# A change to a kernel

A Trainium2 kernel in Tile. Each change is traced through the code before it is run; then its result is given, and at the end why.

## The inputs

From the reference program:

~~~python
D_MODEL = 1024
BATCH = 1
SEQ = 512
DEPTH = 2
GRID_W = 64
CTX_LEN = 256
N_HEADS = 8
N_KV_HEADS = 2
HEAD_DIM = 64
Q_GROUP = N_HEADS // N_KV_HEADS
WINDOW = 128
ATTN_BLOCK = 128
ROPE_THETA = 10000.0
D_SSM = D_MODEL // 2
SSM_GROUP = 16
N_SSM_GROUPS = D_SSM // SSM_GROUP
SSM_STATE = 64
N_EXPERT_GROUPS = 4
EXPERTS_PER_GROUP = 8
N_EXPERTS = N_EXPERT_GROUPS * EXPERTS_PER_GROUP
TOP_K = 2
D_EXPERT = D_MODEL // 2
MOE_BLOCK = 128
Q_W = N_HEADS * HEAD_DIM
KV_W = N_KV_HEADS * HEAD_DIM
D_IN = Q_W + 2 * KV_W + D_SSM + 2 * D_MODEL
EPS = 1e-6
NEG_INF = -1e30
F32 = jnp.float32
kernel_name = 'hybrid_s5_swa_hmoe_prefix'
_drawn_inputs = setup_inputs
def setup_inputs(seed: int = 0) -> dict:
    key = jax.random.key(seed)
    ks = iter(jax.random.split(key, 40))
    nrm = lambda shape: jax.random.normal(next(ks), shape, F32)
    L2 = (DEPTH, 2, N_SSM_GROUPS)
    return {
        'x': nrm((BATCH, SEQ, D_MODEL)),
        'c': nrm((BATCH, D_MODEL)),
        'ctx': nrm((BATCH, CTX_LEN, D_MODEL)),
        'c_ctx': nrm((D_MODEL,)),
        'w_mod': nrm((DEPTH, D_MODEL, 6 * D_MODEL)) * (0.5 * D_MODEL ** -0.5),
        'b_mod': nrm((DEPTH, 6 * D_MODEL)) * 0.01,
        'g_norm1': 1.0 + 0.01 * nrm((DEPTH, D_MODEL)),
        'g_norm2': 1.0 + 0.01 * nrm((DEPTH, D_MODEL)),
        'w_in': nrm((DEPTH, D_MODEL, D_IN)) * D_MODEL ** -0.5,
        'attn_sink': 0.1 * nrm((DEPTH, N_HEADS)),
        'ssm_lam_re': -0.5 + 0.01 * nrm(L2 + (SSM_STATE,)),
        'ssm_lam_im': jnp.pi * jnp.arange(SSM_STATE, dtype=F32) + 0.01 * nrm(L2 + (SSM_STATE,)),
        'ssm_log_dt': jax.random.uniform(next(ks), L2, F32, minval=math.log(1e-3), maxval=math.log(1e-1)),
        'ssm_b_re': nrm(L2 + (SSM_STATE, SSM_GROUP)) * (2 * SSM_GROUP) ** -0.5,
        'ssm_b_im': nrm(L2 + (SSM_STATE, SSM_GROUP)) * (2 * SSM_GROUP) ** -0.5,
        'ssm_c_re': nrm(L2 + (SSM_GROUP, SSM_STATE)) * SSM_STATE ** -0.5,
        'ssm_c_im': nrm(L2 + (SSM_GROUP, SSM_STATE)) * SSM_STATE ** -0.5,
        'ssm_d': nrm((DEPTH, D_SSM)),
        'w_glu': nrm((DEPTH, D_SSM, D_SSM)) * D_SSM ** -0.5,
        'w_br_attn': nrm((DEPTH, Q_W, D_MODEL)) * Q_W ** -0.5,
        'w_br_ssm': nrm((DEPTH, D_SSM, D_MODEL)) * D_SSM ** -0.5,
        'w_out': nrm((DEPTH, D_MODEL, D_MODEL)) * D_MODEL ** -0.5,
        'w_router_group': nrm((DEPTH, D_MODEL, N_EXPERT_GROUPS)) * D_MODEL ** -0.5,
        'w_router_expert': nrm((DEPTH, D_MODEL, N_EXPERTS)) * D_MODEL ** -0.5,
        'w_exp_gate': nrm((DEPTH, N_EXPERTS, D_MODEL, D_EXPERT)) * D_MODEL ** -0.5,
        'w_exp_up': nrm((DEPTH, N_EXPERTS, D_MODEL, D_EXPERT)) * D_MODEL ** -0.5,
        'w_exp_down': nrm((DEPTH, N_EXPERTS, D_EXPERT, D_MODEL)) * D_EXPERT ** -0.5,
        'g_final': 1.0 + 0.01 * nrm((D_MODEL,)),
    }
def setup_inputs(seed=0):
    import zlib
    import numpy as np
    out = dict(_drawn_inputs(seed))
    spreads = {}
    factors = {'b_mod': 3.569,
     'g_norm1': 8.0,
     'g_norm2': 4.457,
     'attn_sink': 8.0,
     'ssm_lam_re': 8.0,
     'ssm_lam_im': 3.062,
     'ssm_log_dt': 3.433,
     'ssm_b_re': 3.676,
     'ssm_b_im': 3.594,
     'ssm_c_re': 3.769,
     'ssm_c_im': 4.125,
     'g_final': 6.238}
    for name, (base, spread) in spreads.items():
        noise = np.random.default_rng([zlib.crc32(name.encode()), seed]).standard_normal(out[name].shape)
        drawn = base * np.exp(spread * noise) if base else spread * noise
        out[name] = __import__('jax').numpy.asarray(drawn.astype(out[name].dtype))
    for name, factor in factors.items():
        out[name] = (out[name] * factor).astype(out[name].dtype)
    return out
~~~

## The kernel

This version passes the check below. Parts that the changes do not touch are left out, as marked.

~~~python
import math
from contextlib import ExitStack
import concourse.bass as bass
import concourse.tile as tile
from concourse import mybir
from concourse.bass import ds
F32 = mybir.dt.float32
F32R = mybir.dt.float32r
BF = mybir.dt.bfloat16
I32 = mybir.dt.int32
AF = mybir.ActivationFunctionType
OP = mybir.AluOpType
AX = mybir.AxisListType
ET = mybir.EngineType
D = 1024
S_LAT = 512
S_CTX = 256
NT = 6
DEPTH = 2
DIN = 3328
E_N = 32
DE = 512
CAP = 64
NB_MAX = 24
# ... lines 25 to 86 left out
def dap(ap, off, dims):
    return bass.AP(tensor=ap.tensor, offset=ap.offset + off, ap=[list(x) for x in dims])
N_MAIN, N_MT, N_MW, N_TEMP, N_LOW, N_PRE, N_FB = 24, 8, 6, 8, 7, 3, 4
def weave(*lists):
    items = []
# ... lines 92 to 94 left out
    for _, _, _, f in sorted(items, key=lambda t: t[:3]):
        f()
class K:
    def __init__(self, es, tc, d, dbg=None):
# ... lines 99 to 103 left out
        self.main = ent(tc.tile_pool(name="main", bufs=1))
        self.temp = ent(tc.tile_pool(name="temp", bufs=N_TEMP))
        self.low = ent(tc.tile_pool(name="low", bufs=N_LOW))
        self.sm = ent(tc.tile_pool(name="sm", bufs=1))
        self.dram = ent(tc.tile_pool(name="scr", bufs=1, space=bass.MemoryType.DRAM))
        self.psum = ent(tc.tile_pool(name="ps", bufs=1, space=bass.MemoryType.PSUM))
    def m4(self, shape, name, dt=F32):
        return self.main.tile(shape, dt, tag="m4", name=name, bufs=N_MAIN)
    def mt(self, shape, name, dt=F32):
        return self.main.tile(shape, dt, tag="mt", name=name, bufs=N_MT)
    def mw(self, shape, name, dt=F32):
        return self.main.tile(shape, dt, tag="mw", name=name, bufs=N_MW)
    def t4(self, shape, name, dt=F32):
        return self.temp.tile(shape, dt, tag="t4", name=name)
    def s2k(self, shape, name, dt=F32):
        return self.low.tile(shape, dt, tag="s2k", name=name)
# ... lines 120 to 125 left out
    def dma(self, out, in_):
        return self.nc.sync.dma_start(out, in_)
    def st(self, out, in_):
        return self.nc.scalar.dma_start(out, in_)
    def copy(self, out, in_):
        self.flip ^= 1
        if self.flip:
            return self.nc.vector.tensor_copy(out, in_)
        return self.nc.scalar.activation(out, in_, AF.Copy)
# ... lines 135 to 143 stand in the diff
        hi = self.mw(shape, name + "h", F32R)
        lo = self.mw(shape, name + "l", F32R)
        self.split(raw, hi, lo, eng)
        return hi, lo
    def w3h(self, src, name, eng=None):
        raw = self.s2k([128, 4, 128], name)
        self.dma(raw, src)
        w = self.mw([128, 2, 4, 128], name + "s", F32R)
        self.split(raw, w[:, 0], w[:, 1], eng)
        return w[:, 0], w[:, 1]
    def mm3(self, ps, w, x, start, stop):
        (wh, wl), (xh, xl) = w, x
        mm = self.nc.tensor.matmul
        mm(ps, wh, xh, start=start, stop=False)
        mm(ps, wh, xl, start=False, stop=False)
        mm(ps, wl, xh, start=False, stop=stop)
    def setup(self):
        nc, d = self.nc, self.d
        self.cT = self.const.tile([128, 8, 2], F32, name="cT")
        self.dma(self.cT, d["cc"])
        self.c = self.const.tile([128, C_K], F32, name="ctab")
        self.dma(self.c, d["const"][:, :C_K])
        c2 = self.s2k([128, C_N - C_K], "ctab2")
        self.dma(c2, d["const"][:, C_K:])
# ... lines 168 to 182 left out
        self.ybuf = self.dram.tile([(E_N + NB_MAX) * CAP, D], F32, name="ybuf")
        self.xm = [self.dram.tile([NT * 128, D], F32, name=f"xm{l}") for l in range(DEPTH)]
        self.xo = self.dram.tile([NT * 128, D], F32, name="xo")
    def clear_overflow(self):
        z = self.t4([128, D], "zero")
        self.nc.vector.memset(z, 0.0)
        o = self.ybuf[E_N * CAP:].rearrange("(p a) d -> p a d", p=128)
        self.dma(o, z[:, None, :].to_broadcast([128, NB_MAX * CAP // 128, D]))
    def mod(self, l):
        nc, d = self.nc, self.d
        w = d["w_mod"][l].rearrange("(p k) n -> p k n", k=8)
        md = self.dram.tile([2, 6144], F32, name=f"md{l}")
        rounds = []
        for i in range(3):
            st = {}
            def part(kk, i=i, st=st):
                if kk == 0:
                    st["ps"] = self.s2("psmod")
                for k in (2 * kk, 2 * kk + 1):
                    wt = []
                    for q in range(2):
                        t = self.mw([128, 2, 512], "wm")
                        self.dma(t, w[:, k, (i * 4 + q * 2) * 512:(i * 4 + q * 2 + 2) * 512].rearrange("p (a n) -> p a n", a=2))
                        wt.append(t)
# ... lines 207 to 223 stand in the diff
                    nc.vector.scalar_tensor_tensor(row[p0:p0 + 64], row[p0:p0 + 64], 1.0, gr[p0:p0 + 64],
# ... lines 225 to 236 stand in the diff
        junk = self.s2k([128, D], "junk", BF)
        nc.scalar.activation(junk, xt, AF.Square, accum_out=st[:, 0:1])
        nc.scalar.activation(st[:, 1:2], st[:, 0:1], AF.Sqrt, scale=1.0 / D, bias=self.cst[:, 0:1])
        nc.vector.reciprocal(st[:, 1:2], st[:, 1:2])
        return st[:, 1:2]
# ... lines 242 to 248 stand in the diff
    def norm1_tile(self, T, xt, rows, rs=None):
        nc = self.nc
        h = self.t4([128, D], "h1")
        self.norm_mod(xt, h, *rows[T < 2], rs)
        for hf in range(2):
            ps = self.a1("ph1")
            for k in range(4):
                kk = hf * 4 + k
                nc.tensor.transpose(ps[:, k * 128:k * 128 + 128], h[:, kk * 128:kk * 128 + 128], self.ident)
            pv = ps.rearrange("p (k c) -> p k c", k=4)
            if T < 2:
                cs = slice(T * 128, T * 128 + 128)
                parts = [(self.hc[0][hf][:, :, cs], self.hc[1][hf][:, :, cs], pv)]
            else:
                cs = slice((T - 2) * 128, (T - 1) * 128)
                parts = [(self.hl[0][hf * 2 + a][:, :, cs], self.hl[1][hf * 2 + a][:, :, cs], pv[:, 2 * a:2 * a + 2])
                         for a in range(2)]
            for hi, lo, src in parts:
                self.split(src, hi, lo, nc.vector)
    def xl(self, k):
        return self.hl[0][k // 2][:, k % 2], self.hl[1][k // 2][:, k % 2]
    def xc(self, k):
        return self.hc[0][k // 4][:, k % 4], self.hc[1][k // 4][:, k % 4]
    def win(self, l, c0, name, eng=None):
        return self.w3(self.d["w_in"][l].rearrange("(k p) n -> p k n", p=128)[:, :, c0:c0 + 128], [128, 8, 128], name,
                       eng=eng)
    def gemm(self, w, lat=True, ctx=True, name="pg"):
        wh, wl = w
# ... lines 277 to 310 left out
    def v_tile(self, l):
# ... lines 312 to 317 left out
        for t0, n in ((0, 2), (2, 4)):
            ps = self.a1("pvt")
# ... lines 320 to 336 left out
        self.al = [self.m4([128, 2, 512], "al") for _ in range(2)]
        self.ac = self.m4([128, 4, 256], "ac") if ctx_out else None
    def attn_part(self, T, gh):
# ... lines 340 to 358 left out
        st = self.sm.tile([128, 5, 2, 2], F32, tag="ast", name="ast", bufs=2)
        P = {}
        for g in range(2):
            hg = gh * 2 + g
            q = self.ql[gh][:, g, n * 128:n * 128 + 128] if n >= 0 else self.qc[:, hg, T * 128:T * 128 + 128]
            ps = [self.s2("pS") for _ in range(2)]
            seen = set()
            for (i, j) in runs:
                for kv in range(2):
                    lo = kv * 64
# ... lines 369 to 376 left out
            for kv in range(2):
                hh = kv * 4 + hg
                nc.vector.tensor_reduce(st[:, 0, kv, g:g + 1], ps[kv][:, :ncol], axis=AX.X, op=OP.max, negate=True)
                nc.vector.tensor_scalar(st[:, 1, kv, g:g + 1], st[:, 0, kv, g:g + 1], 0.125, self.nsink[:, hh:hh + 1],
                                        op0=OP.mult, op1=OP.min)
                p = self.t4([128, 640], "P")
                nc.scalar.activation(p[:, :ncol], ps[kv][:, :ncol], AF.Exp, scale=0.125,
                                     bias=st[:, 1, kv, g:g + 1], accum_out=st[:, 2, kv, g:g + 1])
                P[kv, g] = p
        nc.vector.tensor_sub(st[:, 3], st[:, 1], self.nsink.rearrange("p (k g) -> p k g", k=2)[:, :, gh * 2:gh * 2 + 2])
        nc.scalar.activation(st[:, 4], st[:, 3], AF.Exp)
        nc.vector.tensor_add(st[:, 3], st[:, 4], st[:, 2])
        nc.vector.reciprocal(st[:, 3], st[:, 3])
        for kv in range(2):
            for g in range(2):
                nc.vector.tensor_scalar(P[kv, g][:, :ncol], P[kv, g][:, :ncol], st[:, 3, kv, g:g + 1], None, op0=OP.mult)
        po = self.a1("po")
        for i, kt in enumerate(keys):
# ... lines 395 to 399 left out
            PT = self.s2k([128, 512], "PT")
            self.copy(PT, pt)
            for kv in range(2):
                lo = kv * 64
                nc.tensor.matmul(po[lo:lo + 64, :256], self.v[:, kt, lo:lo + 64], PT[:, kv * 256:kv * 256 + 256],
                                 start=(i == 0), stop=(i == len(keys) - 1))
        pv = po[:, :256].rearrange("p (g q) -> p g q", g=2)
        if n >= 0:
# ... lines 408 to 414 stand in the diff
        tab = self.t4([128, 24, 32], "stab")
        used = []
# ... lines 417 to 424 stand in the diff
        self.dma(Cx, d["bc"][l][:, 0:2])
        self.dma(Bt, d["bc"][l][:, 2:4])
        dt = t32("sdt")
        nc.scalar.activation(dt, ldt, AF.Exp)
        lrd, th, k1, r = t32("slrd"), t32("sth"), t32("sk1"), t32("sr")
        V.tensor_mul(lrd, lr, dt)
        V.tensor_mul(th, li, dt)
        V.tensor_scalar(k1, th, 1.0 / TWO_PI, MAGIC, op0=OP.mult, op1=OP.add)
        V.tensor_scalar(k1, k1, MAGIC, None, op0=OP.subtract)
# ... lines 434 to 436 left out
        V.scalar_tensor_tensor(r, k1, -c1, th, op0=OP.mult, op1=OP.add)
        V.scalar_tensor_tensor(r, k1, -c2, r, op0=OP.mult, op1=OP.add)
        V.scalar_tensor_tensor(r, k1, -c3, r, op0=OP.mult, op1=OP.add)
        V.tensor_scalar(r, r, math.pi, -math.pi, op0=OP.min, op1=OP.max)
        rt = t32("srt")
        V.tensor_scalar(rt, r, 1.0 / TWO_PI, None, op0=OP.mult)
        e1, ex, p, msk = t32("se1"), t32("sex"), t32("sp"), sm.tile([128, 32], mybir.dt.uint32, tag="smsk", name="smsk")
        xc = t32("sxc")
        V.tensor_scalar(xc, lrd, 0.5, -0.5, op0=OP.min, op1=OP.max)
        V.tensor_scalar(p, xc, 1.0 / 9, 1.0, op0=OP.mult, op1=OP.add)
        for q in range(8, 1, -1):
            V.scalar_tensor_tensor(p, p, 1.0 / q, xc, op0=OP.mult, op1=OP.mult)
            V.tensor_scalar(p, p, 1.0, None, op0=OP.add)
        V.tensor_mul(p, p, xc)
        nc.scalar.activation(ex, lrd, AF.Exp)
        V.tensor_scalar(e1, ex, 1.0, None, op0=OP.subtract)
        V.tensor_tensor(msk, xc, lrd, op=OP.is_equal)
        V.copy_predicated(e1, msk, p)
        sh, s1, nr, ai, den = t32("ssh"), t32("ss1"), t32("snr"), t32("sai"), t32("sden")
        nc.scalar.activation(sh, r, AF.Sin, scale=0.5)
# ... lines 457 to 514 left out
        return dict(tau=tau, rho=rho, pw=pw, BC=(Cx, Bt), dd=dd, kd=kd, kf=kf, yd=yd, mats={}, W={})
    def outer(self, s, dst, g0, o, r, conj, E):
        pw, BC = s["pw"], s["BC"]
        sh = [128, 4, 8, 16]
# ... lines 519 to 531 left out
    def ssm_W(self, s, b, E):
        W = self.mt([128, 2, 4, 8, 16], "sW")
# ... lines 534 to 558 left out
    def ssm_win(self, s, b):
        nc = self.nc
        W = s["W"].pop(b)
# ... lines 562 to 568 left out
    def ssm_kern(self, l, s, c):
# ... lines 570 to 574 left out
        for dr in range(2):
            r0 = dr * 64
            for gq in range(2):
                W = s["W"][2 * c + gq]
                for q in range(4):
                    g = g0 + gq * 4 + q
                    for ri in range(2):
                        o = (ri * 32 + g) * 16
                        n = min(32, 1024 - o)
                        nc.tensor.matmul(pk[dr][32 * q:32 * q + n, gq * 128:gq * 128 + 128],
                                         BCf[r0:r0 + 64, o:o + n], W[r0:r0 + 64, ri, q].rearrange("p s m -> p (s m)"),
                                         start=(ri == 0), stop=(ri == 1), skip_group_check=True)
        del s["W"][2 * c], s["W"][2 * c + 1]
        Kt = self.s2k([128, 2, 15, 16], "Kt")
# ... lines 589 to 591 left out
        nc.scalar.activation(Kt[:, :, 8:15], kr[:, :, 1:8], AF.Copy)
        tk = self.sm.tile([128, 2, 16], F32, tag="tk", name="tk")
# ... lines 594 to 598 left out
        for q in range(4):
            self.st(dap(kd, (g0 + q) * 3840, [[240, 16], [4 * 3840, 2], [1, 240]]),
                    Kt[32 * q:32 * q + 16].rearrange("p a s m -> p a (s m)"))
    def ssm_kern2(self, l, s, c):
# ... lines 603 to 605 left out
        KT = self.t4([128, 8, 128], "KT")
        for t in range(8):
            self.dma(KT[t * 16:t * 16 + 16], dap(kd, g0 * 3840 + (7 - t) * 16, [[240, 16], [3840, 8], [1, 128]]))
        Kf = self.t4([128, 8, 128], "Kfs")
        for hf in range(2):
            pt = self.a1("pKt")
            for g in range(4):
# ... lines 613 to 621 stand in the diff
            out.append(lambda c=c: self.ssm_kern(l, s, c))
            if c:
                out.append(lambda c=c: self.ssm_kern2(l, s, c - 1))
        out.append(lambda: self.ssm_kern2(l, s, 3))
        return s, out
    def ssm_in(self, l, s, b, ctx_out):
        nc = self.nc
        V, G = nc.vector, nc.gpsimd
        ncol = 96 if ctx_out else 64
# ... lines 631 to 638 left out
        def rt(ri):
            return m["rot"][:, ri].rearrange("p g c -> p (g c)")
        T1 = self.t4([128, 2, 512], "T1")
        T2 = self.t4([128, 2, 512], "T2")
        V.tensor_mul(T1, pvv, rt(0)[:, None, :].to_broadcast([128, 2, 512]))
        V.tensor_mul(T2, pvv, rt(1)[:, None, :].to_broadcast([128, 2, 512]))
# ... lines 645 to 647 left out
        ZS = self.t4([128, 2, 512], "ZS")
# ... lines 649 to 673 left out
        py = self.a1("py")
# ... lines 675 to 684 left out
    def z_split(self, s, ctx_out):
        nc = self.nc
        ncol = 96 if ctx_out else 64
        s["zl"] = [[self.mt([128, 2, 512], "zl" + "hl"[i], F32R) for _ in range(2)] for i in range(2)]
        if ctx_out:
            s["zc"] = [self.mt([128, 4, 256], "zc" + "hl"[i], F32R) for i in range(2)]
        for k in range(4):
            z = self.t4([128, 8, 96], "z")
            for t in range(8):
                self.dma(z[:, t, :ncol], dap(s["yd"], t * 16 * 3072 + k * 8 * 96, [[96, 8], [3072, 16], [1, ncol]]))
            parts = [(z[:, :, 0:64], s["zl"][0][k // 2][:, k % 2], s["zl"][1][k // 2][:, k % 2])]
            if ctx_out:
                parts.append((z[:, :, 64:96], s["zc"][0][:, k], s["zc"][1][:, k]))
            for src, hi, lo in parts:
                self.split(src.rearrange("p t c -> p c t"), hi.rearrange("p (c t) -> p c t", t=8),
                           lo.rearrange("p (c t) -> p c t", t=8))
    def glu_tile(self, l, s, m, ctx_out):
        nc = self.nc
        if m == 0:
            self.sr = [self.m4([128, 2, 512], "sr") for _ in range(2)]
            if ctx_out:
                self.src = self.m4([128, 4, 256], "src")
        wh, wl = self.w3h(self.d["w_glu"][l].rearrange("(k p) n -> p k n", p=128)[:, :, m * 128:m * 128 + 128], "wglu")
        todo = [(512, lambda k: (s["zl"][0][k // 2][:, k % 2], s["zl"][1][k // 2][:, k % 2]),
                 self.sr[m // 2][:, m % 2])]
        if ctx_out:
            todo.append((256, lambda k: (s["zc"][0][:, k], s["zc"][1][:, k]), self.src[:, m]))
        for n, x, dst in todo:
            ps = self.b1("pglu")
# ... lines 714 to 728 stand in the diff
        nc = self.nc
        pl, pc = self.gemm(self.win(l, (O_GS, O_GA)[which] + m * 128, "wg", eng), True, ctx_out, name="pg")
# ... lines 731 to 737 stand in the diff
        if which == 0 and m == 0:
            self.ml = [self.m4([128, 2, 512], "mgl") for _ in range(4)]
            self.mc = [self.mt([128, 4, 256], "mgc") for _ in range(2)] if ctx_out else None
        bh, bl = self.w3h(d[("w_br_ssm", "w_br_attn")[which]][l].rearrange("(k p) n -> p k n", p=128)
                          [:, :, m * 128:m * 128 + 128], "wbr", eng)
        todo = [(512, 0, lambda k: (x[k // 2][0][:, k % 2], x[k // 2][1][:, k % 2]), self.ml[m // 2][:, m % 2])]
        if ctx_out:
            todo.append((256, 512, lambda k: (x[2][0][:, k], x[2][1][:, k]), self.mc[m // 4][:, m % 4]))
        for n, o, st, dst in todo:
            g = dst if which == 0 else self.s2k([128, 512], "gate")[:, :n]
            self.dma(g, self.gd[which][m, :, o:o + n])
# ... lines 749 to 755 stand in the diff
        hi, lo = self.mw([128, 8, 128], "mlh", F32R), self.mw([128, 8, 128], "mll", F32R)
        if T < 2:
            src = [(self.mc[i][:, :, T * 128:T * 128 + 128], 4) for i in range(2)]
        else:
# ... lines 760 to 766 stand in the diff
        src = self.d["w_out"][l].rearrange("(k p) n -> p k n", p=128)
        hi, lo = self.m4([128, D], "woh", F32R), self.m4([128, D], "wol", F32R)
        for n in range(2):
            cs = slice(n * 512, n * 512 + 512)
            raw = self.s2k([128, 512], "wor")
            self.dma(raw, src[:, k, cs])
            self.split(raw, hi[:, cs], lo[:, cs], self.nc.vector if k % 2 else None)
        return hi, lo
    def out_tile(self, l, i, T, rows, lg, h2d, xsrc):
        nc = self.nc
        gt1, G2, sh2 = rows
        xt = self.t4([128, D], "xt")
        self.dma(xt, xsrc(T))
        ps = self.s2("pwo")
        mg = self.merged_split(T)
        for k in range(8):
            st = (mg[0][:, k], mg[1][:, k])
            for n in range(2):
                cs = slice(n * 512, n * 512 + 512)
                wh, wl = self.wo[k]
                self.mm3(ps[:, cs], st, (wh[:, cs], wl[:, cs]), k == 0, k == 7)
        t = self.t4([128, D], "yt")
        nc.vector.tensor_mul(t, ps, gt1)
        nc.gpsimd.tensor_add(xt, xt, t)
        self.st(self.xm[l][T * 128:T * 128 + 128], xt)
        h2 = self.t4([128, D], "h2")
        self.norm_mod(xt, h2, G2, sh2)
        self.st(h2d[i * 128:i * 128 + 128], h2)
        hT = self.t4([128, 8, 128], "h2T")
        for hf in range(2):
            pt = self.a1("ph2")
            for k in range(4):
                kk = hf * 4 + k
# ... lines 800 to 805 left out
    def route(self, l, lg, nt):
        nc = self.nc
        V = nc.vector
        sm = self.sm
# ... lines 810 to 842 left out
        sg = tl("rsg", [1])
        V.tensor_reduce(sg, eg, axis=AX.X, op=OP.add)
        gp = tl("rgp", [1])
        V.reciprocal(gp, sg)
        pr = tl("rpr", [4, 8])
# ... lines 848 to 899 left out
        for i, src in enumerate((rank, eb[:, None, :].to_broadcast([128, nt, 32]),
                                 db[:, None, :].to_broadcast([128, nt, 32]))):
# ... lines 902 to 909 left out
        slot = sm.tile([128, 2, nt], F32, tag="rslot", name="rslot")
# ... lines 911 to 935 left out
        return dict(w=w, slot=slot, sloti=sloti, idx=idx, befi=befi)
    def expert_w(self, l, e):
        d = self.d
        out = []
        for nm, per in (("w_exp_gate", 2), ("w_exp_up", 2), ("w_exp_down", 1)):
            w = d[nm][l][ds(e, 1)].rearrange("a (k p) f -> p (a k) f", p=128)
            lst = []
            for i in range(4):
                al = self.m4 if per == 2 and i < 3 or per == 1 and i < 2 else self.mt if per == 2 else self.mw
                t = al([128, per, 1024 // per], "xw")
                self.dma(t, w[:, i * per:(i + 1) * per])
                lst.append(t)
            out.append(lst)
        return out
    def expert(self, W, xT, col, yout):
        nc = self.nc
        wg, wu, wd = W
        pg = self.b1("pgu")
        for k in range(8):
            for i, ws in enumerate((wg, wu)):
                for hf in range(2):
                    nc.tensor.matmul(pg[hf * 64:hf * 64 + 64, i * 256:i * 256 + 256], xT[:, k, col:col + 64],
                                     ws[k // 2][:, k % 2, hf * 256:hf * 256 + 256],
                                     start=(k == 0 and i == 0), stop=(k == 7), skip_group_check=True)
        sg = self.s2k([128, 256], "esg")
        nc.scalar.activation(sg, pg[:, :256], AF.Silu)
        hm = self.s2k([128, 256], "ehm")
        nc.vector.tensor_mul(hm, pg[:, 256:512], sg)
        pt = self.a1("pht")
        for j in range(2):
            nc.tensor.transpose(pt[:, j * 128:j * 128 + 128], hm[:, j * 128:j * 128 + 128], self.ident)
        hT = self.s2k([128, 2, 2, 64], "ehT")
        nc.vector.tensor_copy(hT, pt[:, :256].rearrange("p (j h s) -> p j h s", j=2, h=2))
        py = self.b1("pye")
        for f in range(4):
            for hf in range(2):
                nc.tensor.matmul(py[hf * 64:hf * 64 + 64], hT[:, f % 2, f // 2], wd[f][:, 0, hf * 512:hf * 512 + 512],
                                 start=(f == 0), stop=(f == 3))
        y = self.s2k([128, 512], "ey")
# ... lines 975 to 985 stand in the diff
            xT = self.t4([128, 8, 128], "xT")
            for hf in range(2):
                pt = self.a1("pxT")
                for k in range(4):
                    kk = hf * 4 + k
                    nc.tensor.transpose(pt[:, k * 128:k * 128 + 128], xg[:, kk * 128:kk * 128 + 128], self.ident)
# ... lines 992 to 1002 stand in the diff
        with tc.For_i(0, nblk, 1) as ib:
            ev = nc.values_load(rt["befi"][0:1, ds(ib, 1)], engines=(ET.SP,), min_val=0, max_val=E_N - 1)
            W = self.expert_w(l, ev)
            rel = self.sm.tile([128, 2, nt], F32, tag="orel", name="orel")
            nc.vector.tensor_scalar(rel, rt["slot"], ctr[:, 0:1], None, op0=OP.subtract)
            nc.vector.tensor_scalar(ctr, ctr, float(CAP), None, op0=OP.add)
            pi = self.b1("poi")
            for k in range(2):
                for t in range(nt):
                    R = self.sm.tile([128, 64], F32, tag="rR", name="oR", bufs=2)
                    nc.vector.tensor_scalar(R, self.c[:, C_I64:C_I64 + 64], rel[:, k, t:t + 1], None, op0=OP.is_equal)
                    nc.tensor.matmul(pi[0:64, 0:1], R, self.c[:, C_TOK + t:C_TOK + t + 1],
                                     start=(k == 0 and t == 0), stop=(k == 1 and t == nt - 1))
            oi = self.sm.tile([64, 1], I32, tag="oidx", name="oidx")
            nc.vector.tensor_copy(oi, pi[0:64, 0:1])
            xg = self.t4([64, D], "oxg")
            nc.gpsimd.indirect_dma_start(out=xg, out_offset=None, in_=h2d,
                                         in_offset=bass.IndirectOffsetOnAxis(ap=oi[:, 0:1], axis=0))
            xT = self.t4([128, 8, 64], "oxT")
            pt = self.b1("poxT")
            for k in range(8):
                nc.tensor.transpose(pt[:, k * 64:k * 64 + 64], xg[:, k * 128:k * 128 + 128], self.ident[0:64, 0:64])
# ... lines 1025 to 1034 stand in the diff
            nc.gpsimd.indirect_dma_start(out=y, out_offset=None, in_=self.ybuf,
                                         in_offset=bass.IndirectOffsetOnAxis(ap=rt["sloti"][:, k, i:i + 1], axis=0))
            ya.append(y)
# ... lines 1038 to 1045 stand in the diff
        if T < 2:
            return self.d["ctx"][T * 128:T * 128 + 128]
        return self.d["x"][(T - 2) * 128:(T - 1) * 128]
    def mixer(self, l, s, fill3):
        ctx_out = l < DEPTH - 1
        self.gd = [self.dram.tile([8, 128, 768], F32, name=f"gd{l}_{i}") for i in range(2)]
        self.rt = self.m4([128, 2, 512], "rtab")
        self.dma(self.rt, self.d["rope"])
        self.attn_prep(l, ctx_out)
        self.ql = []
        if ctx_out:
            self.qc = self.m4([128, 4, 256], "qTc")
        dense = [lambda: self.k_tile(l), lambda: self.v_tile(l)]
        dense += [lambda g=g: self.q_tile(l, g, ctx_out) for g in range(4)]
        dense += [lambda m=m: self.gate_tile(l, m, 0, ctx_out) for m in range(8)]
        nf = len(fill3) * N_FB // 5
        ssm = []
        for b in range(8):
            ssm.append(lambda b=b: self.ssm_in(l, s, b, ctx_out))
            if b < 7:
                ssm.append(lambda b=b: self.ssm_mats(l, s, b + 1))
                ssm.append(lambda b=b: self.ssm_win(s, b + 1))
            ssm.append(lambda b=b: self.ssm_out(l, s, b, ctx_out))
        self.ssm_mats(l, s, 0)
        self.ssm_win(s, 0)
        weave(ssm, dense, fill3[:nf])
        att = [lambda: self.attn_alloc(ctx_out)]
        att += [lambda T=T, gh=gh: self.attn_part(T, gh)
# ... lines 1074 to 1080 stand in the diff
        if l == 0:
            dense.insert(6, self.clear_overflow)
        weave(att, dense)
        half(1)
        self.wo = []
        weave([lambda m=m: self.br_tile(l, m, 1, h[1], ctx_out, self.nc.vector) for m in range(8)], fill3[nf:],
              [lambda k=k: self.wo.append(self.load_wo(l, k)) for k in range(8)])
# ... lines 1088 to 1112 stand in the diff
                fill = r0[1] + r0[2]
                r1, md1 = self.mod(1)
                for r in r1:
                    fill += r
            self.ud = self.dram.tile([128, 4096], F32, name=f"ud{l}")
            us = [lambda m=m: self.u_tile(l, m) for m in range(4)]
            if l == 0:
                weave(us, pre)
            else:
                weave(us)
            self.mixer(l, s, fill)
            self.tap(f"mg{l}", self.ml[0])
            self.wr = self.sm.tile([128, 8, 36], F32, tag="wr", name="wr")
            self.dma(self.wr, d["w_rt"][l].rearrange("(k p) n -> p k n", p=128))
# ... lines 1127 to 1158 stand in the diff
def prepare(inputs):
    import numpy as np
    a = {n: np.asarray(v) for n, v in inputs.items()}
    o = {}
    o["const"] = constants(np)
    o["x"] = a["x"].reshape(S_LAT, D)
    o["ctx"] = a["ctx"].reshape(S_CTX, D)
    o["cc"] = np.stack([a["c"].reshape(128, 8), a["c_ctx"].reshape(128, 8)], axis=-1)
    for n in ("w_mod", "b_mod", "g_norm1", "g_norm2", "attn_sink", "w_glu", "w_br_ssm", "w_out",
              "w_exp_gate", "w_exp_up", "w_exp_down", "g_final"):
# ... lines 1169 to 1171 left out
    q = wi[:, :, :512].reshape(DEPTH, D, 2, 4, 64).transpose(0, 1, 3, 2, 4).reshape(DEPTH, D, 512)
    o["w_in"] = np.concatenate([wi[:, :, 768:1280], wi[:, :, 512:768], q, wi[:, :, 2304:], wi[:, :, 1280:2304]], axis=2)
    o["w_br_attn"] = a["w_br_attn"].reshape(DEPTH, 2, 4, 64, D).transpose(0, 2, 1, 3, 4).reshape(DEPTH, 512, D)
# ... lines 1175 to 1178 left out
    o["lam"] = np.stack([gp(a["ssm_lam_re"]), gp(a["ssm_lam_im"]), ldt], axis=2)
# ... lines 1180 to 1184 left out
    return {n: np.ascontiguousarray(v) for n, v in o.items()}
# ... lines 1186 to 1200 left out
~~~

## The check

Each version is built for the chip and then run in the instruction-level simulator with its race detector on. The run must end, and the outputs must be finite and agree with the reference within bounds. A version can fail by a data race, a semaphore race, a deadlock, NaN or inf, wrong values, a read of memory that it has not written, or a refusal by the build. The simulator fills memory that was never written with NaN and refuses most reads of bytes that still belong to an earlier tile. Tile gives a tile its slot at its first write; tiles of one tag take their slots in the order in which the code first writes them, while other ready work may be reordered; a deadlock over slots is found when the kernel is built. The race detector takes semaphore waits and drains, with what follows from them, as order. Queue order serves between TensorE's matmuls and transposes, except in the row-tile case below; on another engine it does not order a compute instruction's write after an earlier compute instruction's read, whatever the distance. It also counts as data races, when nothing orders them, two engines on one PSUM bank and 32-partition quadrant, reads included; two matmuls from different row tiles of one tiling mode into one bank and quadrant; and two Pool instructions in which different Q7 cores both read or both write the same 16 partitions, the cores being counted from each operand's start partition. A wait on an engine's compute instruction covers its earlier compute instructions. Most reads of SBUF or PSUM bytes last written under another tensor's name are refused, padding included.

## Change 1, to the kernel above

~~~diff
--- before.py
+++ after.py
@@ -135,9 +135,12 @@
     def tap(self, name, ap):
         if name in self.dbg:
             self.nc.sync.dma_start(self.dbg[name], ap)
-    def split(self, x, hi, lo, lo_eng=None):
-        self.nc.scalar.activation(hi, x, AF.Copy)
-        (lo_eng or self.nc.gpsimd).tensor_sub(lo, x, hi.bitcast(F32))
+    def split(self, x, hi, lo, eng=None, scale=1.0):
+        self.nc.scalar.activation(hi, x, AF.Copy, scale=scale)
+        if scale != 1.0:
+            self.nc.vector.scalar_tensor_tensor(lo, x, scale, hi.bitcast(F32), op0=OP.mult, op1=OP.subtract)
+        else:
+            (eng or self.nc.gpsimd).tensor_sub(lo, x, hi.bitcast(F32))
     def w3(self, src, shape, name, eng=None):
         raw = self.mw(shape, name)
         self.dma(raw, src)
@@ -207,17 +210,21 @@
                     for q in range(4):
                         nc.tensor.matmul(st["ps"][32 * q:32 * q + 32, :512], self.ccT[:, k, :], wt[q // 2][:, q % 2],
                                          start=(k == 0), stop=(k == 7))
-            def end(i=i, st=st):
-                brow = self.s2k([128, 512], "brow")
+            p0 = 64 if i == 0 else 0
+            def begin(i=i, st=st, p0=p0):
+                st["b"] = self.s2k([128, 512], "brow")
                 for q in range(4):
-                    self.dma(brow[32 * q:32 * q + 32],
+                    self.dma(st["b"][32 * q:32 * q + 32],
                              dap(d["b_mod"], l * 6144 + (i * 4 + q) * 512, [[0, 32], [1, 512]]))
                 if i != 1:
-                    p0 = 64 if i == 0 else 0
-                    gr = self.s2k([128, 512], "grow")
+                    st["g"] = self.s2k([128, 512], "grow")
                     for q in range(2):
-                        self.dma(gr[p0 + 32 * q:p0 + 32 * q + 32],
+                        self.dma(st["g"][p0 + 32 * q:p0 + 32 * q + 32],
                                  dap(d["g_norm1" if i == 0 else "g_norm2"], l * D + q * 512, [[0, 32], [1, 512]]))
+            def end(i=i, st=st, p0=p0):
+                if "b" not in st:
+                    begin(i, st, p0)
+                brow, gr = st["b"], st.get("g")
                 row = self.s2k([128, 512], "modrow")
                 nc.vector.tensor_add(row, st["ps"][:, :512], brow)
                 if i != 1:
@@ -225,12 +232,13 @@
                                                    op0=OP.add, op1=OP.mult)
                 for q in range(4):
                     self.st(dap(md, (i * 4 + q) * 512, [[6144, 2], [1, 512]]), row[32 * q:32 * q + 2])
-            rounds.append([lambda kk=kk, part=part: part(kk) for kk in range(4)] + [end])
+            rounds.append(([begin] if l == 0 and i == 0 else []) + [lambda kk=kk, part=part: part(kk) for kk in range(4)] + [end])
         return rounds, md
-    def vrow(self, md, r, v, name, al=None):
-        t = (al or self.m4)([128, D], name)
-        self.dma(t, dap(md, r * 6144 + v * D, [[0, 128], [1, D]]))
+    def vload(self, t, md, r, v, act=False):
+        (self.st if act else self.dma)(t, dap(md, r * 6144 + v * D, [[0, 128], [1, D]]))
         return t
+    def vrow(self, md, r, v, name, al=None, act=False):
+        return self.vload((al or self.m4)([128, D], name), md, r, v, act)
     def rstd(self, xt, st=None):
         nc = self.nc
         st = st if st is not None else self.sm.tile([128, 2], F32, tag="rstd", name="rstd", bufs=4)
@@ -242,7 +250,7 @@
     def norm_mod(self, xt, out, G, SH, rs=None):
         nc = self.nc
         nc.vector.scalar_tensor_tensor(out, xt, self.rstd(xt) if rs is None else rs, G, op0=OP.mult, op1=OP.mult)
-        nc.vector.tensor_add(out, out, SH)
+        nc.gpsimd.tensor_add(out, out, SH)
     def alloc_hT(self):
         self.hl = [[self.m4([128, 2, 512], "hTl" + "hl"[i], F32R) for _ in range(4)] for i in range(2)]
         self.hc = [[self.m4([128, 4, 256], "hTc" + "hl"[i], F32R) for _ in range(2)] for i in range(2)]
@@ -408,7 +416,7 @@
             self.copy(self.al[gh][:, :, n * 128:n * 128 + 128], pv)
         else:
             self.copy(self.ac[:, gh * 2:gh * 2 + 2, T * 128:T * 128 + 128], pv)
-    def ssm_prep(self, l):
+    def ssm_prep(self, l, par=None):
         nc, d = self.nc, self.d
         V = nc.vector
         sm = self.sm
@@ -417,8 +425,9 @@
         def t32(name):
             used.append(name)
             return tab[:, len(used) - 1]
-        par = sm.tile([128, 3, 32], F32, tag="spar", name="spar")
-        self.dma(par, d["lam"][l])
+        if par is None:
+            par = sm.tile([128, 3, 32], F32, tag="spar", name="spar")
+            self.dma(par, d["lam"][l])
         lr, li, ldt = par[:, 0], par[:, 1], par[:, 2]
         Cx = self.m4([128, 2, 32, 16], "sC")
         Bt = self.m4([128, 2, 32, 16], "sB")
@@ -613,9 +622,9 @@
                 nc.tensor.transpose(pt[:, g * 128:g * 128 + 128], KT[:, hf * 4 + g], self.ident)
             self.copy(Kf[:, hf * 4:hf * 4 + 4], pt.rearrange("p (g c) -> p g c", g=4))
         self.st(dap(s["kf"], g0 * 128, [[4096, 128], [1, 1024]]), Kf.rearrange("p g c -> p (g c)"))
-    def ssm_pre(self, l):
+    def ssm_pre(self, l, par=None):
         s = {}
-        out = [lambda: s.update(self.ssm_prep(l))]
+        out = [lambda: s.update(self.ssm_prep(l, par))]
         for c in range(4):
             out.append(lambda c=c: self.ssm_W(s, 2 * c, self.nc.vector))
             out.append(lambda c=c: self.ssm_W(s, 2 * c + 1, self.nc.gpsimd))
@@ -714,15 +723,15 @@
             for k in range(4):
                 self.mm3(ps[:, :n], (wh[:, k], wl[:, k]), x(k), k == 0, k == 3)
             sg = self.s2k([128, 512], "sg")
-            nc.scalar.activation(sg[:, :n], ps[:, :n], AF.Sigmoid)
+            nc.scalar.activation(sg[:, :n], ps[:, :n], AF.Tanh, scale=0.5)
             zh, zl = x(m)
             nc.gpsimd.tensor_add(dst, zh.bitcast(F32), zl.bitcast(F32))
-            nc.vector.tensor_mul(dst, dst, sg[:, :n])
-    def halves(self, xl, xc, name):
+            nc.vector.scalar_tensor_tensor(dst, sg[:, :n], 1.0, dst, op0=OP.add, op1=OP.mult)
+    def halves(self, xl, xc, name, scale):
         out = []
         for x in list(xl) + ([xc] if xc is not None else []):
             hi, lo = self.mt(list(x.shape), name + "h", F32R), self.mt(list(x.shape), name + "l", F32R)
-            self.split(x, hi, lo, self.nc.vector)
+            self.split(x, hi, lo, self.nc.vector, scale)
             out.append((hi, lo))
         return out
     def gate_tile(self, l, m, which, ctx_out, eng=None):
@@ -731,7 +740,7 @@
         for ps, n, o in ((pl, 512, 0), (pc, 256, 512)):
             if ps is not None:
                 g = self.s2k([128, 512], "gs")
-                nc.scalar.activation(g[:, :n], ps[:, :n], AF.Sigmoid)
+                nc.scalar.activation(g[:, :n], ps[:, :n], AF.Tanh, scale=0.5)
                 self.st(self.gd[which][m, :, o:o + n], g[:, :n])
     def br_tile(self, l, m, which, x, ctx_out, eng=None):
         nc, d = self.nc, self.d
@@ -749,7 +758,7 @@
             pb = self.b1("pbr")
             for k in range(4):
                 self.mm3(pb[:, :n], (bh[:, k], bl[:, k]), st(k), k == 0, k == 3)
-            nc.vector.tensor_mul(g, pb[:, :n], g)
+            nc.vector.scalar_tensor_tensor(g, g, 1.0, pb[:, :n], op0=OP.add, op1=OP.mult)
             if which:
                 nc.gpsimd.tensor_add(dst, dst, g)
     def merged_split(self, T):
@@ -760,7 +769,7 @@
             src = [(self.ml[i][:, :, (T - 2) * 128:(T - 1) * 128], 2) for i in range(4)]
         k = 0
         for x, n in src:
-            self.split(x, hi[:, k:k + n], lo[:, k:k + n], self.nc.vector)
+            self.split(x, hi[:, k:k + n], lo[:, k:k + n], self.nc.vector, 0.5)
             k += n
         return hi, lo
     def load_wo(self, l, k):
@@ -975,11 +984,22 @@
         nc.scalar.activation(y, py, AF.Copy)
         for hf in range(2):
             self.st(yout[:, hf * 512:hf * 512 + 512], y[hf * 64:hf * 64 + 64])
-    def moe(self, l, h2d, rt, nt, pre, between=()):
-        nc, tc = self.nc, self.tc
+    def moe(self, l, h2d, rt, nt, pre, between, late):
+        nc = self.nc
         ybuf = self.ybuf
-        between = list(between)
+        W = dict(pre)
         for pr in range(16):
+            if pr == 8:
+                for e in range(16, 18):
+                    W[e] = self.expert_w(l, e)
+                self.overflow(l, h2d, rt, nt)
+            if pr == 15:
+                late[0]()
+            for e in (pr * 2, pr * 2 + 1):
+                if e not in W:
+                    W[e] = self.expert_w(l, e)
+            if pr == 15:
+                late[1]()
             xg = self.t4([128, D], "xg")
             nc.gpsimd.indirect_dma_start(out=xg, out_offset=None, in_=h2d,
                                          in_offset=bass.IndirectOffsetOnAxis(ap=rt["idx"][:, pr:pr + 1], axis=0))
@@ -992,11 +1012,13 @@
                 self.copy(xT[:, hf * 4:hf * 4 + 4], pt.rearrange("p (k c) -> p k c", k=4))
             for i in range(2):
                 e = pr * 2 + i
-                W = pre.pop(e) if e in pre else self.expert_w(l, e)
-                self.expert(W, xT, i * 64, ybuf[e * CAP:(e + 1) * CAP])
+                self.expert(W.pop(e), xT, i * 64, ybuf[e * CAP:(e + 1) * CAP])
             if pr:
                 for f in between[(pr - 1) * len(between) // 13:pr * len(between) // 13]:
                     f()
+    def overflow(self, l, h2d, rt, nt):
+        nc, tc = self.nc, self.tc
+        ybuf = self.ybuf
         ctr = self.sm.tile([128, 1], F32, tag="octr", name="octr")
         nc.vector.memset(ctr, float(E_N * CAP))
         nblk = nc.values_load(rt["befi"][0:1, NB_MAX:NB_MAX + 1], min_val=0, max_val=NB_MAX)
@@ -1025,10 +1047,8 @@
             nc.vector.tensor_copy(xT, pt.rearrange("p (k c) -> p k c", k=8))
             yo = ybuf[E_N * CAP:].rearrange("(b s) d -> b s d", s=CAP)[ds(ib, 1)].rearrange("a s d -> (a s) d")
             self.expert(W, xT, 0, yo)
-    def combine_tile(self, l, i, T, rt, gt2):
-        nc = self.nc
-        xt = self.mw([128, D], "xc")
-        self.dma(xt, self.xm[l][T * 128:T * 128 + 128])
+    def combine_tile(self, l, i, T, xt, rt, gt2):
+        nc = self.nc
         ya = []
         for k in range(2):
             y = self.t4([128, D], "ya")
@@ -1038,8 +1058,7 @@
         nc.scalar.activation(ya[0], ya[0], AF.Copy, scale=rt["w"][:, i, 0:1])
         nc.vector.scalar_tensor_tensor(ya[0], ya[1], rt["w"][:, i, 1:2], ya[0], op0=OP.mult, op1=OP.add)
         nc.vector.tensor_mul(ya[0], ya[0], gt2[T < 2])
-        nc.vector.tensor_add(xt, xt, ya[0])
-        return xt
+        nc.gpsimd.tensor_add(xt, xt, ya[0])
     def xin(self, l, T):
         if l:
             return self.xo[T * 128:T * 128 + 128]
@@ -1074,7 +1093,7 @@
                 for T in ([0, 1] if ctx_out else []) + [2, 3, 4, 5] for gh in range(2)]
         h = {}
         def half(w):
-            h[w] = self.halves(*((self.sr, self.src if ctx_out else None) if w == 0 else (self.al, self.ac)), "sa"[w])
+            h[w] = self.halves(*((self.sr, self.src if ctx_out else None) if w == 0 else (self.al, self.ac)), "sa"[w], (0.5, 1.0)[w])
         dense = [lambda: self.z_split(s, ctx_out)] + [lambda m=m: self.glu_tile(l, s, m, ctx_out) for m in range(4)]
         dense += [lambda: half(0)] + [lambda m=m: self.br_tile(l, m, 0, h[0], ctx_out) for m in range(8)]
         dense += [lambda m=m: self.gate_tile(l, m, 1, ctx_out, self.nc.vector if m % 2 else None) for m in range(8)]
@@ -1088,25 +1107,28 @@
     def run(self):
         nc, d = self.nc, self.d
         self.setup()
+        par = self.sm.tile([128, 3, 32], F32, tag="spar", name="spar")
+        self.dma(par, d["lam"][0])
         r0, md = self.mod(0)
         for f in r0[0]:
             f()
-        xs = []
-        for T in range(NT):
-            xt = self.m4([128, D], "x0")
-            self.dma(xt, self.xin(0, T))
-            xs.append(xt)
-        s, pre = self.ssm_pre(0)
+        rows = {c: (self.vrow(md, int(c), 1, "G1", self.mt, True), self.vrow(md, int(c), 0, "SH1", self.mt, True))
+                for c in (False, True)}
+        order = [2, 3, 4, 5, 0, 1]
+        xs = {}
+        for T in order:
+            xs[T] = self.m4([128, D], "x0")
+            self.dma(xs[T], self.xin(0, T))
+        s, pre = self.ssm_pre(0, par)
         pre.pop(0)()
         rs = self.sm.tile([128, NT, 36], F32, tag="lg", name="rs6")
-        rs = [self.rstd(xt, rs[:, T, 0:2]) for T, xt in enumerate(xs)]
-        rows = {c: (self.vrow(md, int(c), 1, "G1", self.mt), self.vrow(md, int(c), 0, "SH1", self.mt)) for c in (True, False)}
+        rs = {T: self.rstd(xs[T], rs[:, T, 0:2]) for T in order}
         self.alloc_hT()
-        for T in range(NT):
+        for T in order:
             self.norm1_tile(T, xs[T], rows, rs[T])
         for l in range(DEPTH):
             last = l == DEPTH - 1
-            tiles = list(range(2, NT)) if last else list(range(NT))
+            tiles = [2, 3, 4, 5] if last else [2, 3, 4, 5, 0, 1]
             nt = len(tiles)
             fill = []
             if not last:
@@ -1127,32 +1149,52 @@
             h2d = self.dram.tile([nt * 128, D], F32, name=f"h2d{l}")
             lg = self.sm.tile([128, NT, 36], F32, tag="lg", name="lg")
             for i, T in enumerate(tiles):
-                if T in (0, 2):
+                if i in (0, 4):
                     rows = tuple(self.vrow(md, int(T < 2), v, f"row{v}") for v in (2, 4, 3))
                 self.out_tile(l, i, T, rows, lg, h2d, lambda T, l=l: self.xin(l, T))
             early = {e: self.expert_w(l, e) for e in range(N_PRE)}
             rt = self.route(l, lg, nt)
             self.tap(f"idx{l}", rt["idx"])
             s1, pre = (None, []) if last else self.ssm_pre(1)
-            self.moe(l, h2d, rt, nt, early, pre)
-            gt2 = {c: self.vrow(md, int(c), 5, "gt2", self.mt) for c in ((True, False) if not last else (False,))}
-            if last:
-                gf = self.m4([128, D], "gf")
-                self.dma(gf, dap(d["g_final"], 0, [[0, 128], [1, D]]))
-                for i, T in enumerate(tiles):
-                    xt = self.combine_tile(l, i, T, rt, gt2)
-                    o = self.t4([128, D], "fo")
-                    nc.vector.scalar_tensor_tensor(o, xt, self.rstd(xt), gf, op0=OP.mult, op1=OP.mult)
-                    self.st(d["out"][(T - 2) * 128:(T - 1) * 128], o)
-            else:
+            wh = {}
+            def late0(l=l, last=last, md=md, md1=None if last else md1, wh=wh):
+                al = self.m4
+                wh["gt2"] = {c: self.mt([128, D], "gt2") for c in ((True, False) if not last else (False,))}
+                if last:
+                    wh["gf"] = al([128, D], "gf")
+                else:
+                    wh["rows"] = {c: (al([128, D], "G1"), al([128, D], "SH1")) for c in (True, False)}
+                wh["x"] = [al([128, D], "xc") for _ in range(4)]
+            def late1(l=l, last=last, md=md, md1=None if last else md1, wh=wh, tiles=tiles):
+                for c, t in wh["gt2"].items():
+                    self.vload(t, md, int(c), 5)
+                for i in range(4):
+                    self.dma(wh["x"][i], self.xm[l][tiles[i] * 128:tiles[i] * 128 + 128])
+                if last:
+                    self.dma(wh["gf"], dap(d["g_final"], 0, [[0, 128], [1, D]]))
+                else:
+                    for c, (g, sh) in wh["rows"].items():
+                        self.vload(g, md1, int(c), 1)
+                        self.vload(sh, md1, int(c), 0)
+            self.moe(l, h2d, rt, nt, early, pre, (late0, late1))
+            for T in tiles[4:]:
+                xt = self.mw([128, D], "xc")
+                self.dma(xt, self.xm[l][T * 128:T * 128 + 128])
+                wh["x"].append(xt)
+            if not last:
                 md = md1
                 s = s1
                 self.alloc_hT()
-                rows = {c: (self.vrow(md, int(c), 1, "G1"), self.vrow(md, int(c), 0, "SH1")) for c in (True, False)}
-                for i, T in enumerate(tiles):
-                    xt = self.combine_tile(l, i, T, rt, gt2)
+            for i, T in enumerate(tiles):
+                xt = wh["x"][i]
+                self.combine_tile(l, i, T, xt, rt, wh["gt2"])
+                if last:
+                    o = self.t4([128, D], "fo")
+                    nc.vector.scalar_tensor_tensor(o, xt, self.rstd(xt), wh["gf"], op0=OP.mult, op1=OP.mult)
+                    self.st(d["out"][(T - 2) * 128:(T - 1) * 128], o)
+                else:
                     self.st(self.xo[T * 128:T * 128 + 128], xt)
-                    self.norm1_tile(T, xt, rows)
+                    self.norm1_tile(T, xt, wh["rows"])
 def kernel_body(tc, d, dbg=None, layers=DEPTH):
     with ExitStack() as es:
         K(es, tc, d, dbg).run()
~~~

### Trace

1. Hunks in order.
 - `split`: gains `scale`; a scaled form runs on Vector.
 - `mod`: bias and norm loads move to `begin`; tag s2k.
 - `vload`/`vrow`: optional Activation queue.
 - `norm_mod`: the shift add moves to GpSimd.
 - `ssm_prep`/`ssm_pre`: optional `par`.
 - `glu_tile`, `gate_tile`, `br_tile`, `halves`, `merged_split`: Sigmoid becomes Tanh of half the input, with factors 0.5.
 - `moe`: weights of both experts load before the gather; `overflow` runs at pr 8 with experts 16 and 17 loaded; `late` runs at pr 15. Tags m4 (24), mt (8), mw (6).
 - `combine_tile`: takes `xt`; its last add is on GpSimd.
 - `run`: tile order [2,3,4,5,0,1], early rows, late loads in m4 and mt.

2. `split` with scale 0.5: `hi` = round(0.5x), `lo` = 0.5x − hi. Are the operands legal? `x` is `self.sr`, `self.src`, `self.ml` or `self.mc`, all SBUF, so the Vector instruction has two SBUF inputs, both from partition 0. Calls passing an engine do so in fourth position, so the rename closes for every printed call.

3. Tanh algebra. sigmoid(v) = 0.5(1 + tanh(v/2)). In glu, `dst` = (tanh+1)·z is twice the old value, and `(0.5, 1.0)[w]` halves it for w = 0. In `br_tile`, g = (tanh+1)·pb is twice the old product for both `which` values; their sum is doubled, and `merged_split` passes 0.5. The attention input keeps 1.0. All factors cancel. `pb` is the only PSUM input of that instruction, within the one-PSUM-input limit the Trainium skill gives on its PSUM page. In-place use of `g` and `dst` is element for element.

4. `mod` closures. `end` calls the name `begin`, which after the loop means the i=2 function. Does it load the wrong bias? The call is `begin(i, st, p0)`, with all three supplied from `end`'s defaults, and of `mod`'s other names the body uses only `self`, `l` and `d`. Round 1 has no "g", and `gr` is None only where `i != 1` guards its use. For layer 0 round 0, `begin` is the first item and holds two s2k slots of 7 over four parts, whose printed lines take no s2k. Partitions read from `grow` are p0..p0+64, exactly those written by q = 0,1.

5. Early rows. Round 0 writes chunks 0 to 3 of `md`, columns 0..2047, and v = 0 and 1 read columns 0..2047. The Activation-queue loads read the DRAM tile `md`; Tile adds the wait on the stores. mt takes 4 slots; m4 has 6 x0 + Cx, Bt + 12 hT = 20 of 24.

6. `norm_mod` add on GpSimd: `out` and `SH` are SBUF tiles over all 128 partitions, so each Q7 core keeps its own 16. The final add in `combine_tile` is likewise SBUF only. No PSUM operand reaches GpSimd.

7. Tile order. `h2d` row block i, `lg` and combine's `[:, i]` are all by i. In layer 1 i already differed from T while `route` takes nt = 4, so an index by T would not have worked there. Row loads at i = 0 (T = 2, c = 0) and i = 4 (T = 0, c = 1) are right; layer 1 has only i = 0. m4: 4 ml + 16 wo + 3 rows = 23, so one of the three new row tiles finds a free slot, and the other two follow releases of tiles whose last reader, T = 5, precedes.

8. Expert slots: gate and up take 3 m4 + 1 mt each, down takes 2 m4 + 2 mw. Per expert: 8 m4, 2 mt, 2 mw. pr 0 has experts 0, 1, 2 from `early`, so 24 m4. pr 1 loads 3 after 0 is released. Then prep writes Cx and Bt, first written after expert 3, and experts 4 and 5 follow. Expert e does not need the weights of e+1, so loading both first makes no cycle.

9. pr 8 in layer 0. `between` has 1 + 15 + 1 = 17 entries. pr 7 ends at 7·17//13 = 9, so entries 0..8 are done: Cx, Bt and one sW (b = 4) live. m4: 2 + 16 (experts 16, 17) = 18, six free. The loop's expert wants 8. Does it hang? Experts 16 and 17 compute after the loop, and their xg follows `oxg` in t4, so they cannot free anything.

10. Tracing the loop's first writes: gate 3 m4, up 3 m4 fill the six. Down tiles 0 and 1 are the seventh and eighth. The `pg` matmuls need only `wg`, `wu`, `xT`; `xT` comes from the GpSimd gather and `poxT`, none of it behind the down loads. After these matmuls the gate and up tiles are released, and the down loads take those slots. mt: 4 + 2 + 1 sW = 7 of 8. mw: 4 + 2 = 6 of 6. So the loop runs with nothing spare in m4. Whether lines 457 to 514 or 534 to 558 keep another m4, or more than one further mt, is left out. Layer 1 has no Cx there: 24 exactly.

11. The loop beside live DMAs: experts 16 and 17 are written before the loop and read after it; Tile's waits and the back-edge barrier cover them. `ctr` and `rt` are ready before. The ybuf rows of the loop start at E_N·CAP, apart from expert rows, and combine reads come after both.

12. pr 15. `late0` only calls tile(); first writes come in `late1`, after experts 30 and 31. m4 then: 2 + 16 = 18, six free: 4 xc and two row tiles; the other two row tiles wait for expert 30. Is there a cycle on the sync queue? Experts 30 and 31 were loaded earlier on it, their gather is on GpSimd, their stores on Activation, and `between` ended at pr 14 (13·17//13 = 17). Nothing they need sits behind the waiting loads. mt: 4 + 2 gt2.

13. After moe: m4 = 2 + 4 xc + 4 rows + 12 hT = 22 of 24; two more xc in mw of 6. Layer 1: gf + 4 xc, one gt2.

14. Late data: `xm[l]` was stored in `out_tile`; `md1` is complete since all rounds were in `fill`. Default arguments freeze `md` and `md1` before `md = md1`. gt2 keys True and False match `T < 2`; the last layer only asks for False. Each of the late tiles is written whole by DMA before `combine_tile` reads it.

15. `par` is loaded in `run` for layer 0 under the one-slot tag spar; layer 1's `par` follows its last reader. `rs` is a dict by T, read by `rs[T]`. Both close.

16. Weighing: no printed line gives a wrong factor, an unwritten read or an illegal operand. The riskiest spot is the overflow loop in layer 0 with six free m4 slots; it closes by the order of `expert_w`, gate and up before down, and the `pg` matmuls that release them. A hidden m4 holder would turn it into a deadlock. Forecast: it passes.

Verdict before the run: it passes the check (chance of passing: 77 in 100).

### Result

The version deadlocked.

~~~text
DeadlockException: Deadlock detected!
Tile octr_14849 (needed by I-14850, InstMemset from kernel.py::1023) is waiting for a slot of tag 'octr' (without tag= or offset=, a tile's tag is its name) of pool 'sm' (bufs=1); all of that tag's slots are held by octr_7818.
Tile tk_8951 (needed by I-8952, InstTensorTensor from kernel.py::603) is waiting for a slot of tag 'tk' (without tag= or offset=, a tile's tag is its name) of pool 'sm' (bufs=1); all of that tag's slots are held by tk_8340.
Tile xw_7856 (needed by I-7834, BassTileLoopBlock from kernel.py::1025) is waiting for a slot of tag 'm4' of pool 'main' (bufs=24); only 19 of that tag's slots are held (by sB_6477, sC_6476, spw_6531, xw_7770, xw_7772, xw_7774, xw_7778, xw_7780, xw_7782, xw_7786, xw_7788, xw_7794, xw_7796, xw_7798, xw_7802, xw_7804, xw_7806, xw_7810, xw_7812), but this control-flow block can't start until as many are free as its body uses.
If the tiles on a line above must be live at the same time, raise bufs= for their tag or give some of them another tag.
  line 1239, in kernel: with _tile.TileContext(nc) as tc:
~~~

## Trying a fix

The third line names the fault: the block at `with tc.For_i(0, nblk, 1) as ib:` cannot start, because 19 of 24 m4 slots are held: `sB`, `sC`, `spw` and 16 `xw`. The 16 are experts 16 and 17, eight each, loaded by `for e in range(16, 18):` and read only after the loop. Five slots are free; the body's `expert_w` writes eight m4 tiles. Step 10 let the down tiles reuse slots inside the body and missed `spw`; the block wants its slots before it starts. The `octr` and `tk` lines are likely consequences. A repair can hold fewer weights across the loop. Moving `overflow` later while keeping two experts loaded likely gains nothing, since layer 1's mixer probably still reads the three prep tiles. Loading expert 16 alone keeps the early load and the order.

~~~diff
--- before.py
+++ after.py
@@ -991,5 +991,5 @@
         for pr in range(16):
             if pr == 8:
-                for e in range(16, 18):
+                for e in range(16, 17):
                     W[e] = self.expert_w(l, e)
                 self.overflow(l, h2d, rt, nt)
~~~

In layer 0 the loop now meets 3 + 8 = 11 held m4 slots, so 13 are free for at most eight. Layer 1 meets 8 instead of 16. The mw count is 2 + 2 of 6, and mt has room beside the sW tiles. Expert 17 is loaded after the loop by `if e not in W`. A later fault that the build never reached, at pr 15 or in layer 1, remains the main risk; with `spw` counted, the state after moe is 23 of 24. Chance of passing: 77 in 100.

The patched version passed the check.

The pass confirms that with expert 16 alone loaded early the loop is admitted and no later fault follows; the patched version was not run on a chip. It cures the fault by lowering what is held at the loop's entry. It gives up expert 17's load ahead of the loop, in both layers, though layer 1's 16 + 8 = 24 fits by count. That layer 1's mixer reads the preparation tiles was a guess at left-out lines, and untested.

## Why change 1 failed

The deciding rule is the build's own: a `tc.For_i` block is admitted whole, so the slots that the tiles first written in its body take have to be free when it starts; what the body releases later does not count. Before the change, `overflow` stood after all sixteen pairs, when no expert's weights were still held. Next to the preparation tiles the body then had ample room.

On a chip. The build stops while the instructions are being ordered, so no program exists and nothing reaches a chip.

The trace in hindsight. Step 10 went wrong. Step 9 had found the place and the shortage: "The loop's expert wants 8", with six free by its count and experts 16 and 17 unable to release.

Step 10 then let the loop start with six slots: "After these matmuls the gate and up tiles are released, and the down loads take those slots." It assumed without checking that a `tc.For_i` can start before as many slots are free as its body uses. Step 9's own figures, 2 + 16 held and 8 wanted, add up to 26 against `N_MAIN` = 24, which already fails under the block rule, without `spw`.

The totals of steps 5, 9, 12 and 13 omit `spw`, which the message shows in m4.

Step 12 also misplaces the end of `between`: the upper bound `pr * len(between) // 13` reaches 17 at `pr` 13, not 14. That slip does not affect the verdict. Step 16 repeats the fault of step 10 where it says that the loop "closes by the order of `expert_w`". Its warning pointed at the right place but rested on a hidden holder that was not needed.

To carry over. When a control-flow block such as `tc.For_i` is put where other tiles are live, add the slots of each tag that its body uses to those held at its entry by other tiles, not used in the body, that are still needed after it, and compare the sum with the tag's `bufs`. Do not count on releases inside the body to admit it.
